# A change to a kernel

A Trainium2 kernel in Tile for eight cores. Each change is traced through the code before it is run; then its result is given, and at the end why.

## The inputs

From the reference program:

~~~python
D_MODEL = 1024
BATCH = 1
SEQ = 512
DEPTH = 1
EPS = 1e-6
SSM_EXPAND = 2
D_INNER = SSM_EXPAND * D_MODEL
SSM_HEAD_DIM = 64
N_SSM_HEADS = D_INNER // SSM_HEAD_DIM
N_SSM_GROUPS = 4
D_STATE = 128
SSM_CONV = 4
SSM_CHUNK = 128
CONV_DIM = D_INNER + 2 * N_SSM_GROUPS * D_STATE
D_SC = D_MODEL
SC_CONV = 3
N_ATT_HEADS = 16
ATT_HEAD_DIM = 64
ATT_V_DIM = 64
Q_LORA = 384
KV_LORA = 256
N_IDX_HEADS = 8
D_IDX = 64
TOPK_MAX = 256
Q_BLOCK = 128
ATT_SCALE = ATT_HEAD_DIM ** -0.5
IDX_SCALE = (N_IDX_HEADS * D_IDX) ** -0.5
N_EXPERT_GROUPS = 4
EXPERTS_PER_GROUP = 4
N_EXPERTS = N_EXPERT_GROUPS * EXPERTS_PER_GROUP
D_EXPERT = 512
TOP_K_EXPERTS = 2
SPLIT_SIZES = (D_INNER, CONV_DIM, N_SSM_HEADS,
               D_SC, D_SC, D_SC,
               Q_LORA, KV_LORA, D_IDX, N_IDX_HEADS,
               D_MODEL, D_MODEL, D_MODEL)
SPLIT_POINTS = tuple(int(v) for v in np.cumsum(SPLIT_SIZES)[:-1])
N_IN = int(sum(SPLIT_SIZES))
F32 = jnp.float32
~~~

The reference program's inputs, by name, type and shape, before any split over the cores:

~~~text
x: bfloat16 [1, 512, 1024]
norm1_g: bfloat16 [1, 1024]
w_in: bfloat16 [1, 1024, 12008]
ssm_conv_w: bfloat16 [1, 4, 3072]
ssm_conv_b: bfloat16 [1, 3072]
ssm_dt_bias: bfloat16 [1, 32]
ssm_a_log: bfloat16 [1, 32]
ssm_d: bfloat16 [1, 32]
ssm_norm_g: bfloat16 [1, 2048]
ssm_w_out: bfloat16 [1, 2048, 1024]
sc_conv_w: bfloat16 [1, 3, 1024]
sc_w_out: bfloat16 [1, 1024, 1024]
att_q_norm_g: bfloat16 [1, 384]
att_kv_norm_g: bfloat16 [1, 256]
idx_k_norm_g: bfloat16 [1, 64]
att_w_uq: bfloat16 [1, 384, 16, 64]
idx_w_q: bfloat16 [1, 384, 8, 64]
att_w_uk: bfloat16 [1, 16, 64, 256]
att_w_uv: bfloat16 [1, 16, 256, 64]
att_w_out: bfloat16 [1, 1024, 1024]
mix_w_out: bfloat16 [1, 1024, 1024]
norm2_g: bfloat16 [1, 1024]
moe_w_group: bfloat16 [1, 1024, 4]
moe_b_group: bfloat16 [1, 4]
moe_w_expert: bfloat16 [1, 1024, 16]
moe_b_expert: bfloat16 [1, 16]
moe_w_gate: bfloat16 [1, 16, 1024, 512]
moe_w_up: bfloat16 [1, 16, 1024, 512]
moe_w_down: bfloat16 [1, 16, 512, 1024]
final_norm_g: bfloat16 [1024]
~~~

## The kernel

This version passes the check below. Parts that the changes do not touch are left out, as marked.

~~~python
from concourse import mybir
import concourse.bass as bass
from concourse.masks import make_identity
AF = mybir.ActivationFunctionType
ALU = mybir.AluOpType
AX = mybir.AxisListType
bf = mybir.dt.bfloat16
f16 = mybir.dt.float16
f32 = mybir.dt.float32
G = [list(range(8))]
ALL = ("core_a", "core_b", "hbm")
EPS = 1e-6
DBG = None
def input_shard_spec():
    return {
        "sc_conv_w": (None, None, ALL),
        "ssm_d": (None, ALL),
        "moe_w_gate": (None, ALL, None, None),
        "moe_w_up": (None, ALL, None, None),
        "moe_w_down": (None, ALL, None, None),
    }
def kernel(tc, ins, outs):
# ... lines 23 to 25 left out
    V, S, P, T, D = nc.vector, nc.scalar, nc.gpsimd, nc.tensor, nc.sync
    W = ins["w_in"]
    def dbg(name, ap):
        if DBG is None:
            return
        t = nc.dram_tensor(name, list(ap.shape), ap.dtype)
        DBG[name] = 1
        D.dma_start(out=t[tuple(slice(None) for _ in ap.shape)], in_=ap)
    def exchange(dst, src, **kw):
        with tc.collective(replica_groups=G, shared_outs=[dst], sems=1) as cc:
            (recv,) = cc.sems
            inc = cc.remote_dma_broadcast_einops(dst, src, remote_sem=recv, **kw)
            cc.wait_inc(recv, inc, acquire=[dst])
    with tc.sbuf_pool(name="ov", bufs=1) as ov, tc.sbuf_pool(name="sb", bufs=1) as pool, \
            tc.sbuf_pool(name="wk", bufs=2) as wk, tc.psum_pool(name="ps", bufs=4) as pp, tc.manual_schedule(engines={mybir.EngineType.SP, mybir.EngineType.Pool}):
        def psum(tag, dt=f32, n=512):
            return pp.tile([128, n], dt, name="ps_" + tag, tag=tag, bufs=dict(p=3, l=2, t=2, o=1)[tag])
        def psa(dt=f32, n=512, tag="p"):
            return psum(tag, dt, n)
        def psb(dt=f32, n=512):
            return psum("l", dt, n)
        def sb(shape, dt, name, tag=None):
            if isinstance(tag, int):
                return ov.tile(shape, dt, name=name, offset=tag)
            return pool.tile(shape, dt, name=name, tag=tag or name)
        def tmpf(shape=(128, 512), dt=f32):
            return wk.tile(list(shape), dt, name="tmpf", tag="tmpf", bufs=6)
        def urgent():
            g = tc.high_priority()
            g.__enter__()
            return lambda: g.__exit__(None, None, None)
        def after(dma, ins):
            tc.add_manual_dep(dma.ins, ins.ins.name, mybir.DependencyInfo(
                mybir.DependencyClass.Sync, mybir.DependencyReason.DATA), reason="bulk load behind an exchange")
# ... lines 60 to 62 left out
        S.dma_start(out=g1[:], in_=ins["norm1_g"][0:1, :].to_broadcast([64, 1024]))
# ... lines 64 to 68 left out
        hi, lo = slice(64, 128), slice(0, 64)
        def wcols(t, at, off, n, step):
            return D.dma_start(out=t[:, :, at:at + n],
                        in_=W[0, :, bass.ds(step + off, n)].rearrange("(k p) n -> p k n", p=128))
# ... lines 73 to 89 left out
        P.dma_start(out=prm[8:12, :], in_=cw[0, :, bass.ds((pid // 2) * 128 + 2048, 128)])
        P.dma_start(out=prm[12:16, :], in_=cw[0, :, bass.ds((pid // 2) * 128 + 2560, 128)])
# ... lines 92 to 99 left out
        def rstd(dst, ss, inv, n, np_=slice(0, 128)):
            V.tensor_scalar(out=dst, in0=ss, scalar1=inv, scalar2=EPS, op0=ALU.mult, op1=ALU.add)
            P.tensor_tensor(out=dst, in0=dst, in1=mhalf[np_].to_broadcast([np_.stop - np_.start, n]), op=ALU.pow)
# ... lines 103 to 116 left out
        def send(n, dst, src, **kw):
            inc = cc.remote_dma_broadcast_einops(dst, src, remote_sem=cc.sems[n], **kw)
            cc.wait_inc(cc.sems[n], inc, acquire=[dst])
# ... lines 120 to 128 left out
        for hl in range(2):
# ... lines 130 to 134 left out
        P.dma_start(out=prm[16:18, :], in_=cb[0, bass.ds(pid * 256, 256)].rearrange("(j p) -> j p", p=128))
        P.dma_start(out=prm[18:19, :], in_=cb[0:1, bass.ds((pid // 2) * 128 + 2048, 128)])
        P.dma_start(out=prm[19:20, :], in_=cb[0:1, bass.ds((pid // 2) * 128 + 2560, 128)])
        P.dma_start(out=prm[20:23, :], in_=ins["sc_conv_w"][0])
        P.dma_start(out=prm[23:39, :], in_=ins["ssm_norm_g"][0].rearrange("(j p) -> j p", p=128))
# ... lines 140 to 146 left out
        for hl in range(2):
# ... lines 148 to 162 left out
        P.affine_select(out=cmask[64:128, :], in_=cmask[64:128, :], compare_op=ALU.is_ge, fill=-1e30, base=192,
                        pattern=[[-1, 704]], channel_multiplier=1)
        P.affine_select(out=cmask[0:64, :], in_=cmask[0:64, :], compare_op=ALU.is_ge, fill=-1e30, base=448,
                        pattern=[[-1, 704]], channel_multiplier=1)
        tri = sb([128, 128], f32, "tri")
        P.affine_select(out=tri[:], in_=ones32[:], compare_op=ALU.is_ge, fill=0.0, base=0,
                        pattern=[[1, 128]], channel_multiplier=-1)
        P.iota(iota[:], pattern=[[1, 128]], base=-1024, channel_multiplier=0, allow_small_or_imprecise_dtypes=True)
        dtx = sb([128, 3, 32], f32, "dtx")
        V.tensor_tensor(out=dtx[hi, 0], in0=pl[hi, 328:360], in1=gkv[hi, 320:352], op=ALU.add)
        V.tensor_scalar(out=dtx[hi, 1], in0=dtx[hi, 0], scalar1=-1.0, scalar2=None, op0=ALU.mult)
        V.tensor_tensor(out=dtx[hi, 1], in0=dtx[hi, 1], in1=dtx[hi, 0], op=ALU.min)
        widx = sb([128, 8], f32, "widx")
        V.tensor_scalar(out=widx[hi], in0=pl[hi, 320:328], scalar1=512.0 ** -0.5, scalar2=None, op0=ALU.mult)
        V.tensor_scalar(out=widx[lo], in0=pl[lo, 384:392], scalar1=512.0 ** -0.5, scalar2=None, op0=ALU.mult)
# ... lines 178 to 180 left out
        V.scalar_tensor_tensor(out=knf[hi], in0=pl[hi, 256:320], scalar=rsl[hi, 0:1], in1=gkv[hi, 256:320],
                               op0=ALU.mult, op1=ALU.mult)
        kst = sb([128, 2, 2, 64], f16, "kst")
        V.tensor_copy(kst[hi, 0], knf[hi].unsqueeze(1).to_broadcast([64, 2, 64]))
        V.tensor_tensor(out=kst[hi, 1], in0=knf[hi].unsqueeze(1).to_broadcast([64, 2, 64]), in1=kst[hi, 0], op=ALU.subtract)
        kvf = tmpf([128, 256])
        V.scalar_tensor_tensor(out=kvf[hi], in0=pl[hi, 0:256], scalar=rsl[hi, 1:2], in1=gkv[hi, 0:256],
                               op0=ALU.mult, op1=ALU.mult)
        kvs = tmpf([128, 2, 256], f16)
        V.tensor_copy(kvs[hi, 0, :], kvf[hi])
        V.tensor_tensor(out=kvs[hi, 1, :], in0=kvf[hi], in1=kvs[hi, 0, :], op=ALU.subtract)
# ... lines 192 to 194 left out
        for hl in range(2):
# ... lines 196 to 203 left out
        V.scalar_tensor_tensor(out=cqf[:], in0=pl[lo, 0:384], scalar=rsl[lo, 2:3], in1=gq[:], op0=ALU.mult, op1=ALU.mult)
        cqs = tmpf([64, 2, 384], f16)
        V.tensor_copy(cqs[:, 0, :], cqf[:])
        V.tensor_tensor(out=cqs[:, 1, :], in0=cqf[:], in1=cqs[:, 0, :], op=ALU.subtract)
        pt = psum("t", f16, 384)
        for hl in range(2):
# ... lines 210 to 214 left out
        S.activation(dtx[hi, 1], dtx[hi, 1], AF.Ln, bias=ones32[hi, 0:1])
        dd = sb([128, 2, 32], f32, "dd")
        V.scalar_tensor_tensor(out=dd[hi, 0], in0=dtx[hi, 0], scalar=0.0, in1=dtx[hi, 1], op0=ALU.max, op1=ALU.add)
        V.scalar_tensor_tensor(out=dd[hi, 1], in0=dd[hi, 0], scalar=-1.0, in1=dtx[hi, 2], op0=ALU.mult, op1=ALU.mult)
# ... lines 219 to 225 left out
        after(D.dma_start(out=wqi[:], in_=ins["idx_w_q"][0].rearrange("(k p) h d -> p k (h d)", p=128)), gate_h)
        after(wcols(wS, 256, 4096, 128, (pid // 2) * 128), gate_h)
        wuq = sb([128, 3, 1024], bf, "wuq", 14976)
        after(D.dma_start(out=wuq[:], in_=ins["att_w_uq"][0].rearrange("(k p) h d -> p k (h d)", p=128)), gate_kv)
# ... lines 230 to 236 left out
        wuv = sb([128, 16, 2, 64], bf, "wuv", 77824)
# ... lines 238 to 241 left out
        for h in range(2):
            D.dma_start(out=g2[h * 64:h * 64 + 64, :],
                        in_=ins["norm2_g"][0:1, h * 512:h * 512 + 512].to_broadcast([64, 512]))
            D.dma_start(out=gf[h * 64:h * 64 + 64, :],
                        in_=ins["final_norm_g"][h * 512:h * 512 + 512].unsqueeze(0).to_broadcast([64, 512]))
            D.dma_start(out=x2own[h * 64:h * 64 + 64, :],
                        in_=ins["x"][0, bass.ds(pid * 64, 64), h * 512:h * 512 + 512])
# ... lines 249 to 251 left out
        br = sb([128, 20], bf, "br")
        D.dma_start(out=br[:, 0:4], in_=ins["moe_b_group"][0:1, :].to_broadcast([128, 4]))
        D.dma_start(out=br[:, 4:20], in_=ins["moe_b_expert"][0:1, :].to_broadcast([128, 16]))
        def wfull(src, n, name, at):
            t = sb([128, n, 1024], bf, name, at)
            for j in range(0, n, 2):
                D.dma_start(out=t[:, j:j + 2, :],
                            in_=ins[src][0, j * 128:(j + 2) * 128, :].rearrange("(k p) n -> p k n", p=128))
            return t
        def proj(wt, off, gates=(None, None)):
            ps = psum("p")
            i = 0
            for hl in range(2):
                for k in range(8):
                    m = T.matmul(ps[:], wt[:, k, off:off + 128], hA[:, :, hl, k, :], start=(i == 0), stop=(i == 15))
                    if k == 0 and gates[hl] is not None:
                        after(m, gates[hl])
                    i += 1
            return ps
        def conv_silu(ps, taps, bias, dst):
            u = tmpf()
            S.activation(u[:], ps[:], AF.Identity, scale=hpar[:, taps[3]:taps[3] + 1], bias=hpar[:, bias:bias + 1])
            yield
            for j in range(1, 4):
                V.scalar_tensor_tensor(out=u[:, j:512], in0=ps[:, 0:512 - j], scalar=hpar[:, taps[3 - j]:taps[3 - j] + 1],
                                       in1=u[:, j:512], op0=ALU.mult, op1=ALU.add)
                yield
            th = tmpf()
            S.activation(th[:], u[:], AF.Tanh)
            yield
            V.scalar_tensor_tensor(out=dst, in0=th[:], scalar=1.0, in1=u[:], op0=ALU.add, op1=ALU.mult)
            yield
        def chain(*gens):
            for g in gens:
                yield from g
        def run(g, n=None):
            while n is None or n > 0:
                try:
                    next(g)
                except StopIteration:
                    return
                n = None if n is None else n - 1
        xsT = sb([128, 2, 512], f32, "xsT", 135168)
        BT = sb([128, 512], f32, "BT")
        CT = sb([128, 512], f32, "CT")
# ... lines 297 to 300 left out
        T.transpose(pt[:, 0:39], prm[:], idb[0:39, 0:39])
        par = sb([128, 39], f32, "par")
        V.tensor_copy(par[:], pt[:, 0:39])
        hpar = sb([128, 20], f32, "hpar")
        V.tensor_scalar(out=hpar[:], in0=par[:, 0:20], scalar1=0.5, scalar2=None, op0=ALU.mult)
        cv0 = conv_silu(ps_x0, [0, 2, 4, 6], 16, xsT[:, 0, :])
        run(cv0, 2)
        done = urgent()
        pqi = psum("l")
        for h in range(8):
            i = 0
            for hl in range(2):
                for k in range(3):
                    for b0 in (0, 64):
                        pe_qi = T.matmul(pqi[b0:b0 + 64, h * 64:(h + 1) * 64], wqi[:, k, h * 64:(h + 1) * 64],
                                 cqT[:, hl, k, :], start=(i == 0), stop=(i == 5), skip_group_check=True)
                    i += 1
        stk = sb([128, 8, 64], f16, "stk")
        stkf = stk[:].rearrange("p a b -> p (a b)")
        S.activation(stkf, pqi[:], AF.Copy)
        V.tensor_tensor(out=stkf[64:128], in0=pqi[64:128, :], in1=stkf[64:128], op=ALU.subtract)
        done()
        run(cv0, 1)
        score = sb([128, 256], f32, "score")
        V.tensor_copy(score[:], cmask[:, bass.ds(448 - pid * 64, 256)])
        ps_x1 = proj(wS, 128, (None, pe_qi))
        def dots(hp):
            done = urgent()
            pd = psum("l")
            for j in range(2):
                h = hp * 2 + j
                for idx in range(2):
                    for half in range(2):
                        T.matmul(pd[half * 64:half * 64 + 64, j * 256:(j + 1) * 256], stk[:, h, :],
                                 kvA[:, half * 4:half * 4 + 4, idx, :], start=(idx == 0), stop=(idx == 1),
                                 skip_group_check=True)
            rl = tmpf()
            S.activation(rl[:], pd[:], AF.Relu)
            for j in range(2):
                h = hp * 2 + j
                V.scalar_tensor_tensor(out=score[:], in0=rl[:, j * 256:(j + 1) * 256], scalar=widx[:, h:h + 1],
                                       in1=score[:], op0=ALU.mult, op1=ALU.add)
            done()
        for hp in range(4):
            dots(hp)
            if hp < 2:
                run(cv0, 1)
        dbg("d_score", score[:])
        run(cv0)
        cv1 = conv_silu(ps_x1, [1, 3, 5, 7], 17, xsT[:, 1, :])
        top = sb([128, 128], f32, "top")
        work = sb([128, 256], f32, "work")
        def topk():
            cur = score
            for r in range(16):
                with tc.high_priority():
                    V.max(out=top[:, r * 8:(r + 1) * 8], in_=cur[:])
                yield
                if r < 15:
                    with tc.high_priority():
                        V.match_replace(out=work[:], in_to_replace=top[:, r * 8:(r + 1) * 8], in_values=cur[:], imm_value=-3e38)
                    cur = work
                    yield
        tk_gen = topk()
        def weave(a, b):
            for _ in b:
                run(a, 1)
        def att_q():
            pqT = psum("l")
            for m in range(8):
                i = 0
                for hl in range(2):
                    for k in range(3):
                        T.matmul(pqT[:, m * 64:(m + 1) * 64], wuq[:, k, m * 128:(m + 1) * 128], cqT[:, hl, k, :],
                                 start=(i == 0), stop=(i == 5))
                        i += 1
            S.activation(qsf[:, 0], pqT[:], AF.Copy)
            yield
            V.tensor_tensor(out=qsf[:, 1], in0=pqT[:], in1=qsf[:, 0], op=ALU.subtract)
            yield
        qs = sb([128, 2, 8, 64], f16, "qs", "T2a")
        qsf = qs[:].rearrange("p a b c -> p a (b c)")
        ql = sb([128, 2, 2, 8, 2, 64], f16, "ql", 90112)
        def q_lat(rt, par_):
            pl_ = psum("l")
            b0 = par_ * 64
            for hp in range(8):
                for hl in range(2):
                    T.matmul(pl_[:, hp * 64:(hp + 1) * 64], wuk[b0:b0 + 64, hp, rt * 128:(rt + 1) * 128],
                             qs[b0:b0 + 64, hl, hp, :], start=(hl == 0), stop=(hl == 1))
            plv = pl_[:].rearrange("p (a b) -> p a b", a=8)
            S.activation(ql[:, rt, 0, :, par_, :], plv, AF.Copy)
            yield
            V.tensor_tensor(out=ql[:, rt, 1, :, par_, :], in0=plv, in1=ql[:, rt, 0, :, par_, :], op=ALU.subtract)
            yield
        idd = sb([64, 8], f32, "idd")
# ... lines 397 to 401 left out
        def dt_part():
# ... lines 403 to 406 left out
            for c in range(4):
                T.matmul(ps[:, c * 8:c * 8 + 8], ddA[:, 2 * c:2 * c + 2, :].rearrange("p a b -> p (a b)"), idd[:],
                         start=True, stop=True)
            V.tensor_copy(ddk[:].rearrange("p a b -> p (a b)"), ps[:, 0:32])
            yield
            ps = psum("t", f32, 64)
            T.matmul(ps[:, 0:16], tri[:], ddk[:, :, 4:8], start=True, stop=True)
            T.matmul(ps[:, 16:32], ones32[:], ddk[:, :, 4:8], start=True, stop=True)
            V.tensor_copy(cs[:].rearrange("p a b -> p (a b)"), ps[:, 0:16])
            V.tensor_copy(cend[:].rearrange("p a b -> p (a b)"), ps[:, 16:32])
            yield
            V.tensor_tensor(out=dte[:], in0=cend[:], in1=cs[:], op=ALU.subtract)
            S.activation(dte[:], dte[:], AF.Exp)
            S.activation(dend[:], cend[:], AF.Exp)
            yield
        zs = sb([128, 2, 512], f32, "zs", 139264)
        def zpart(j, ps):
            th = tmpf()
            S.activation(th[:], ps[:], AF.Tanh, scale=0.5)
            yield
            V.scalar_tensor_tensor(out=zs[:, j, :], in0=th[:], scalar=1.0, in1=ps[:], op0=ALU.add, op1=ALU.mult)
            yield
        kvt = sb([128, 2, 4, 256], f16, "kvt", 153600)
        def kv_tok():
            for hl in range(2):
                pt = psum("t", f16, 1024)
                for kt in range(4):
                    for rt in range(2):
                        for b in range(2):
                            T.transpose(pt[b * 64:b * 64 + 64, kt * 256 + rt * 128:kt * 256 + rt * 128 + 128],
                                        kvA[:, 2 * kt + b, 2 + 2 * hl + rt, :], id16[:])
                S.activation(kvt[:, hl].rearrange("p a b -> p (a b)"), pt[:], AF.Copy)
                yield
        ps_B = proj(wS, 256, (pe_qi, None))
        weave(tk_gen, cv1)
        run(tk_gen, 2)
        aq = att_q()
        run(aq, 1)
        ps_C = proj(wS, 384)
        weave(tk_gen, chain(aq, conv_silu(ps_B, [8, 9, 10, 11], 18, BT[:])))
        run(tk_gen, 2)
        ql00, ql01, ql10, ql11 = q_lat(0, 0), q_lat(0, 1), q_lat(1, 0), q_lat(1, 1)
        run(ql00, 1)
        run(ql01, 1)
        ps_z = proj(wS, 512)
        weave(tk_gen, chain(ql00, ql01, conv_silu(ps_C, [12, 13, 14, 15], 19, CT[:])))
        run(tk_gen, 2)
        run(ql10, 1)
        run(ql11, 1)
        ps_z1 = proj(wS, 640)
        wao = wfull("att_w_out", 8, "wao", 49152)
        weave(tk_gen, chain(ql10, ql11, zpart(0, ps_z)))
        wso = wfull("ssm_w_out", 16, "wso", 0)
        run(tk_gen, 3)
        dtp = dt_part()
        run(dtp, 2)
        ps_s0 = proj(wX, 0)
        weave(tk_gen, chain(zpart(1, ps_z1), dtp))
        for _ in kv_tok():
            pass
        ps_s1 = proj(wX, 128)
        run(tk_gen)
        scc = tmpf()
        S.activation(scc[:], ps_s0[:], AF.Copy)
        vp = sb([128, 514], f32, "vp")
        V.memset(vp[:, 0:2], 0.0)
        V.tensor_tensor(out=vp[:, 2:514], in0=scc[:], in1=ps_s1[:], op=ALU.mult)
        id232 = sb([128, 2, 2, 64], f32, "id232")
        V.tensor_copy(id232[:], id32[:].rearrange("p (a t) -> p a t", a=2).unsqueeze(2).to_broadcast([128, 2, 2, 64]))
        idsh = sb([128, 128], f32, "idsh")
        V.memset(idsh[:], 0.0)
# ... lines 478 to 480 left out
        def selw(idn, a):
            return (id232 if idn is id32 else id216)[:, a].rearrange("p a b -> p (a b)")
        done = urgent()
        pt = psum("t")
        for a in range(2):
            T.matmul(pt[:, a * 128:(a + 1) * 128], selw(id32, a), top[:], start=True, stop=True)
        done()
        ps_s2 = proj(wX, 256)
        done = urgent()
        tab = tmpf([128, 256])
        V.tensor_copy(tab[:], pt[:, 0:256])
        cand = sb([128, 129], f32, "cand")
        V.tensor_tensor(out=cand[:, 0:127], in0=tab[:, 0:127], in1=tab[:, 254:127:-1], op=ALU.min)
# ... lines 494 to 496 left out
        V.tensor_reduce(out=thr[:], in_=cand[:], axis=AX.X, op=ALU.max)
        V.tensor_scalar(out=thr[:], in0=thr[:], scalar1=-1e29, scalar2=None, op0=ALU.max)
        ctr = sb([128, 2], f32, "ctr")
        gt = tmpf([128, 256])
        V.tensor_scalar(out=gt[:], in0=score[:], scalar1=thr[:, 0:1], scalar2=0.0, op0=ALU.is_gt, op1=ALU.add, accum_out=ctr[:, 0:1])
        eq = tmpf([128, 256])
        V.tensor_scalar(out=eq[:], in0=score[:], scalar1=thr[:, 0:1], scalar2=0.0, op0=ALU.is_equal, op1=ALU.add, accum_out=ctr[:, 1:2])
        pc = psum("t", f32, 2)
        for a in range(2):
            T.matmul(pc[:, 0:1], selw(id32, a), ctr[:, 0:1], start=(a == 0), stop=False)
        T.matmul(pc[:, 0:1], idsh[:], ctr[:, 1:2], start=False, stop=True)
        pos = tmpf([128, 256])
        V.tensor_tensor_scan(out=pos[:], data0=eq[:], data1=eq[:], initial=0.0, op0=ALU.add, op1=ALU.bypass)
        base = sb([128, 1], f32, "base")
        V.tensor_copy(base[:], pc[:, 0:1])
        V.tensor_scalar(out=pos[:], in0=pos[:], scalar1=base[:, 0:1], scalar2=128.0, op0=ALU.add, op1=ALU.is_le)
        V.tensor_tensor(out=eq[:], in0=eq[:], in1=pos[:], op=ALU.mult)
        sel = sb([128, 256], f16, "sel")
        V.tensor_tensor(out=sel[:], in0=eq[:], in1=gt[:], op=ALU.add)
        pm = psum("l")
        for a in range(2):
            T.matmul(pm[:, a * 256:(a + 1) * 256], selw(id16, a), sel[:], start=True, stop=True)
        mneg = sb([128, 512], f32, "mneg", "T2a")
        V.tensor_scalar(out=mneg[:], in0=pm[:], scalar1=1e30, scalar2=-1e30, op0=ALU.mult, op1=ALU.add)
# ... lines 521 to 526 left out
        def side():
# ... lines 528 to 530 left out
            for c2 in range(2):
# ... lines 532 to 536 left out
                for c in range(2 * c2, 2 * c2 + 2):
                    V.tensor_tensor(out=xdt[:, c], in0=pt[:, (c % 2) * 256:(c % 2) * 256 + 256].rearrange("p (h d) -> p h d", h=4),
                                    in1=ddk[:, c, 0:4].unsqueeze(2).to_broadcast([128, 4, 64]), op=ALU.mult)
                yield
            P.tensor_tensor(out=xde[:, 0:3], in0=xdt[:, 0:3],
                            in1=dte[:, 0:3, :].unsqueeze(3).to_broadcast([128, 3, 4, 64]), op=ALU.mult)
            Bk = sb([128, 3, 128], f32, "Bk", 126976)
            pt = psum("p")
            for c in range(3):
                T.transpose(pt[:, c * 128:(c + 1) * 128], BT[:, c * 128:(c + 1) * 128], id32[:])
            S.activation(Bk[:].rearrange("p a b -> p (a b)"), pt[:, 0:384], AF.Copy)
            yield
            cbm = sb([128, 4, 128], f32, "cbm")
            ps = psum("p")
            for c in range(4):
                T.matmul(ps[:, c * 128:(c + 1) * 128], BT[:, c * 128:(c + 1) * 128], CT[:, c * 128:(c + 1) * 128],
                         start=True, stop=True)
            V.tensor_tensor(out=cbm[:], in0=ps[:].rearrange("p (a b) -> p a b", a=4),
                            in1=tri[:].unsqueeze(1).to_broadcast([128, 4, 128]), op=ALU.mult)
            yield
            vc = tmpf()
            S.activation(vc[:], vp[:, 2:514], AF.Copy, scale=par[:, 22:23])
            for j in range(2):
                V.scalar_tensor_tensor(out=vc[:], in0=vp[:, j:j + 512], scalar=par[:, 20 + j:21 + j], in1=vc[:],
                                       op0=ALU.mult, op1=ALU.add)
            V.tensor_tensor(out=us[:, :, 0, :], in0=vc[:].rearrange("p (s t) -> p s t", s=8),
                            in1=ps_s2[:].rearrange("p (s t) -> p s t", s=8), op=ALU.mult)
            yield
            for c in range(3):
                ps = psum("p", f32, 256)
                T.matmul(ps[:, 0:256], Bk[:, c, :], xde[:, c].rearrange("p a b -> p (a b)"), start=True, stop=True)
                psv = ps[:, 0:256].rearrange("p (a b) -> p a b", a=4)
                if c == 0:
                    V.tensor_copy(st[:, 0], psv)
                else:
                    V.tensor_tensor(out=st[:, c], in0=st[:, c - 1],
                                    in1=dend[:, c, :].unsqueeze(2).to_broadcast([128, 4, 64]), op=ALU.mult)
                    V.tensor_tensor(out=st[:, c], in0=st[:, c], in1=psv, op=ALU.add)
            yield
            def decay(h):
                dec = ov.tile([128, 512], f32, name="dec%d" % h, offset=81920 + (h % 2) * 4096)
                Cd = ov.tile([128, 512], f32, name="Cd%d" % h, offset=81920 + (h % 2) * 4096 + 2048)
                ps = psum("p")
                for c in range(4):
                    T.matmul(ps[:, c * 128:(c + 1) * 128], ddk[:, c, 4 + h:5 + h].to_broadcast([128, 128]), tri[:],
                             start=True, stop=True)
                for c in range(4):
                    V.tensor_scalar(out=dec[:, c * 128:(c + 1) * 128], in0=ps[:, c * 128:(c + 1) * 128],
                                    scalar1=cs[:, c, h:h + 1], scalar2=0.0, op0=ALU.subtract, op1=ALU.min)
                S.activation(dec[:], dec[:], AF.Exp)
                P.tensor_tensor(out=dec[:], in0=dec[:], in1=cbm[:].rearrange("p a b -> p (a b)"), op=ALU.mult)
                S.activation(Cd[:], ps[:], AF.Exp)
                P.tensor_tensor(out=Cd[:], in0=Cd[:], in1=CT[:], op=ALU.mult)
                return dec, Cd
            for j in range(2):
                dcs = []
                for h2 in range(2):
                    dcs.append(decay(2 * j + h2))
                    yield
                    ps = proj(wX, 384 + (2 * j + h2) * 128) if 2 * j + h2 < 3 else None
                    if ps is not None:
                        S.activation(us[:, :, 1 + 2 * j + h2, :], ps[:].rearrange("p (s t) -> p s t", s=8), AF.Tanh, scale=0.5)
                    yield
                ps = psum("p")
                for c in range(4):
                    cs_ = slice(c * 128, (c + 1) * 128)
                    for h2 in range(2):
                        T.matmul(ps[h2 * 64:h2 * 64 + 64, cs_], xdt[:, c, 2 * j + h2, :], dcs[h2][0][:, cs_],
                                 start=True, stop=(c == 0), skip_group_check=True)
                    if c > 0:
                        for h2 in range(2):
                            T.matmul(ps[h2 * 64:h2 * 64 + 64, cs_], st[:, c - 1, 2 * j + h2, :], dcs[h2][1][:, cs_],
                                     start=False, stop=True, skip_group_check=True)
                yt = tmpf()
                V.scalar_tensor_tensor(out=yt[:], in0=xsT[:, j, :], scalar=dskip[:, j:j + 1], in1=ps[:],
                                       op0=ALU.mult, op1=ALU.add)
                V.scalar_tensor_tensor(out=ygs[:, :, j, :], in0=yt[:].rearrange("p (s t) -> p s t", s=8), scalar=0.5,
                                       in1=zs[:, j, :].rearrange("p (s t) -> p s t", s=8), op0=ALU.mult, op1=ALU.mult)
                yield
            exchange(ygA[:], ygs[:], rearrange="R p S a f -> S p R a f")
            exchange(uA[:], us[:], rearrange="R p S a f -> S p R a f")
            wco = wfull("sc_w_out", 8, "wco", 32768)
            yield
            yield
            done = urgent()
            ygf = ygA[:].rearrange("p r a t -> p (r a) t")
            sq = sb([128, 16, 64], f32, "sq", 81920)
            S.activation(sq[:], ygf, AF.Square)
            pg = psum("p", f32, 4)
            for g in range(4):
                for k in range(4):
                    T.matmul(pg[0:64, g:g + 1], sq[:, g * 4 + k, :], ones32[:, 0:1], start=(k == 0), stop=(k == 3),
                             skip_group_check=True)
            ssg = sb([64, 4], f32, "ssg")
            V.tensor_scalar(out=ssg[:], in0=pg[0:64, 0:4], scalar1=1.0 / 512, scalar2=EPS, op0=ALU.mult, op1=ALU.add)
            P.tensor_tensor(out=ssg[:], in0=ssg[:], in1=mhalf[0:64].to_broadcast([64, 4]), op=ALU.pow)
            ygn = sb([128, 16, 64], f32, "ygn", 135168)
            P.tensor_tensor(out=ygn[:], in0=ygf, in1=par[:, 23:39].unsqueeze(2).to_broadcast([128, 16, 64]), op=ALU.mult)
            done()
            yield
            done = urgent()
            dg = sb([64, 4, 64], f32, "dg")
            V.tensor_tensor(out=dg[:], in0=id32[0:64, 0:64].unsqueeze(1).to_broadcast([64, 4, 64]),
                            in1=ssg[:].unsqueeze(2).to_broadcast([64, 4, 64]), op=ALU.mult)
            pg = psum("p", f32, 256)
            T.matmul(pg[:, 0:256], ones32[0:64, :], dg[:].rearrange("p a b -> p (a b)"), start=True, stop=True)
            V.tensor_tensor(out=ygn[:].rearrange("p (g k) t -> p g k t", g=4), in0=ygn[:].rearrange("p (g k) t -> p g k t", g=4),
                            in1=pg[:, 0:256].rearrange("p (g t) -> p g t", g=4).unsqueeze(2).to_broadcast([128, 4, 4, 64]), op=ALU.mult)
            done()
            yield
            with tc.high_priority():
                yg2 = split(ygn[:], "yg2", 139264)
            yield
            rY = tmpf([128, 8, 64])
            for _ in outproj(wso, lambda k: yg2[:, :, k, :], 16, "pp", rY):
                yield
            V.scalar_tensor_tensor(out=mg[:], in0=uA[:, :, 1, :], scalar=1.0, in1=rY[:],
                                   op0=ALU.add, op1=ALU.mult)
            u2 = split(uA[:, :, 0, :], "u2", 110592)
            yield
            tmp = tmpf([128, 8, 64])
            for _ in outproj(wco, lambda k: u2[:, :, k, :], 8, "pp", tmp):
                yield
            V.scalar_tensor_tensor(out=tmp[:], in0=uA[:, :, 2, :], scalar=1.0, in1=tmp[:],
                                   op0=ALU.add, op1=ALU.mult)
            V.tensor_tensor(out=mg[:], in0=mg[:], in1=tmp[:], op=ALU.add)
            yield
        def split(src, name, tag):
            t = sb([128, 2] + list(src.shape[1:]), f16, name, tag)
            S.activation(t[:, 0], src, AF.Copy)
            V.tensor_tensor(out=t[:, 1], in0=src, in1=t[:, 0], op=ALU.subtract)
            return t
        def outproj(w, rhs, n, banks, res):
            pss = [psum(t) for t in banks]
            for dt in range(8):
                at = dt % 4 * 128
                for k in range(n):
                    T.matmul(pss[dt // 4][:, at:at + 128], w[:, k, dt * 128:(dt + 1) * 128], rhs(k),
                             start=(k == 0), stop=(k == n - 1), skip_group_check=True)
                if dt % 4 == 3:
                    pv = pss[dt // 4][:].rearrange("p (a x t) -> p a x t", a=4, x=2)
                    rv = res[:, dt - 3:dt + 1, :]
                    S.activation(rv, pv[:, :, 1, :], AF.Copy)
                    V.tensor_tensor(out=rv, in0=rv, in1=pv[:, :, 0, :], op=ALU.add)
                if dt % 2:
                    yield
        mg = sb([128, 8, 64], f32, "mg", "x_own")
        po = psum("o")
        def attention():
            def logits(hp):
                pl = psum("l")
                i = 0
                for rt in range(2):
                    for (a, b) in ((0, 0), (0, 1), (1, 0)):
                        T.matmul(pl[:], ql[:, rt, a, hp].rearrange("p a b -> p (a b)"), kvA[:, :, 2 + 2 * b + rt, :],
                                 start=(i == 0), stop=(i == 5))
                        i += 1
                lg = tmpf()
                V.scalar_tensor_tensor(out=lg[:], in0=pl[:], scalar=0.125, in1=mneg[:], op0=ALU.mult, op1=ALU.add)
                mx = wk.tile([128, 1], f32, name="mx", tag="mx", bufs=2)
                V.tensor_reduce(out=mx[:], in_=lg[:], axis=AX.X, op=ALU.max, negate=True)
                sm = wk.tile([128, 1], f32, name="sm", tag="sm", bufs=2)
                S.activation(lg[:], lg[:], AF.Exp, bias=mx[:, 0:1], accum_out=sm[:])
                return lg, sm
            def probs(lg, sm):
                V.reciprocal(sm[:], sm[:])
                pr = wk.tile([128, 2, 512], f16, name="pr", tag="pr", bufs=2)
                S.activation(pr[:, 0], lg[:], AF.Copy, scale=sm[:, 0:1])
                V.scalar_tensor_tensor(out=pr[:, 1], in0=lg[:], scalar=sm[:, 0:1], in1=pr[:, 0], op0=ALU.mult, op1=ALU.subtract)
                return pr
            pend = logits(0)
            yield
            for hp in range(8):
                pr = probs(*pend)
                if hp < 7:
                    pend = logits(hp + 1)
                yield
                if hp % 2 == 0:
                    pT = ov.tile([128, 2, 4, 256], f16, name="pT%d" % hp, offset=98304 + (hp // 2 % 2) * 4096)
                pt = psum("t", f16, 1024)
                for hl in range(2):
                    for kt in range(4):
                        T.transpose(pt[:, hl * 512 + kt * 128:hl * 512 + (kt + 1) * 128], pr[:, hl, kt * 128:(kt + 1) * 128], id16[:])
                S.activation(pT[:, :, :, (hp % 2) * 128:(hp % 2) * 128 + 128],
                             pt[:].rearrange("p (x a b) -> p x a b", x=2, a=4), AF.Copy)
                yield
                if hp % 2 == 1:
                    ps = psum("t")
                    for rt in range(2):
                        i = 0
                        for (a, b) in ((0, 0), (0, 1), (1, 0)):
                            for kt in range(4):
                                T.matmul(ps[:, rt * 256:rt * 256 + 256], kvt[:, a, kt, rt::2], pT[:, b, kt, :],
                                         start=(i == 0), stop=(i == 11), skip_group_check=True)
                                i += 1
                    psv = ps[:].rearrange("p (r n) -> p r n", r=2)
                    ol = tmpf([128, 2, 2, 256], f16)
                    S.activation(ol[:, 0], psv, AF.Copy)
                    V.tensor_tensor(out=ol[:, 1], in0=psv, in1=ol[:, 0], op=ALU.subtract)
                    yield
                    for h in range(hp * 2 - 2, hp * 2 + 2):
                        pa, c = h % 2, (h % 4) * 64
                        i = 0
                        for hl in range(2):
                            for rt in range(2):
                                T.matmul(po[pa * 64:pa * 64 + 64, (h // 2) * 64:(h // 2) * 64 + 64], wuv[:, h, rt, :],
                                         ol[:, hl, rt, c:c + 64], start=(i == 0), stop=(i == 3), skip_group_check=True)
                                i += 1
                    yield
        att = attention()
        sd = side()
        run(att, 1)
        run(sd, 4)
        while True:
            n = object()
            a = next(sd, n)
            b = next(att, n)
            if a is n and b is n:
                break
        wmx = wfull("mix_w_out", 8, "wmx", 65536)
        oT = split(po[:], "oT", 108544)
        tmp2 = tmpf([128, 8, 64])
        run(outproj(wao, lambda k: oT[:, :, k * 64:(k + 1) * 64], 8, "ll", tmp2))
        V.scalar_tensor_tensor(out=tmp2[:], in0=uA[:, :, 3, :], scalar=1.0, in1=tmp2[:],
                               op0=ALU.add, op1=ALU.mult)
        V.tensor_tensor(out=mg[:], in0=mg[:], in1=tmp2[:], op=ALU.add)
        mgs = sb([128, 2, 8, 64], f16, "mgs", 106496)
        V.tensor_scalar(out=mgs[:, 0], in0=mg[:], scalar1=0.5, scalar2=None, op0=ALU.mult)
        V.scalar_tensor_tensor(out=mgs[:, 1], in0=mg[:], scalar=0.5, in1=mgs[:, 0], op0=ALU.mult, op1=ALU.subtract)
        wgu = sb([128, 2, 2, 8, 512], bf, "wgu", 0)
        wd = sb([128, 2, 4, 1024], bf, "wd", 32768)
        for e in range(2):
            D.dma_start(out=wgu[:, 0, e], in_=ins["moe_w_gate"][0, e].rearrange("(k p) n -> p k n", p=128))
            D.dma_start(out=wgu[:, 1, e], in_=ins["moe_w_up"][0, e].rearrange("(k p) n -> p k n", p=128))
            D.dma_start(out=wd[:, e], in_=ins["moe_w_down"][0, e].rearrange("(k p) n -> p k n", p=128))
        px = psa()
        i = 0
        for r in range(8):
            for hl in range(2):
                for dh in range(2):
                    T.matmul(px[dh * 64:dh * 64 + 64, :], mgs[:, hl, r, :], wmx[:, r, dh * 512:(dh + 1) * 512],
                             start=(i == 0), stop=(i == 15), skip_group_check=True)
                i += 1
        x2 = sb([128, 512], f32, "x2", 98304)
        V.tensor_tensor(out=x2[:], in0=x2own[:], in1=px[:], op=ALU.add)
        dbg("d_x2", x2[:])
        def rownorm(src, name):
            ss = sb([128, 1], f32, "ss" + name)
            junk = tmpf([128, 1024], f16)
            S.activation(junk[:, 0:512], src, AF.Square, accum_out=ss[:])
            ps = psa(f32, 4)
            for a in range(2):
                T.matmul(ps[:, 0:1], selw(id32, a), ss[:], start=(a == 0), stop=(a == 1))
            rs = sb([128, 1], f32, "rs" + name)
            V.tensor_copy(rs[:], ps[:, 0:1])
            rstd(rs[:], rs[:], 1.0 / 1024, 1)
            return rs
        rs2 = rownorm(x2[:], "2")
        h2 = sb([128, 512], f32, "h2", "CT")
        V.scalar_tensor_tensor(out=h2[:], in0=x2[:], scalar=rs2[:, 0:1], in1=g2[:], op0=ALU.mult, op1=ALU.mult)
        h2s = sb([128, 2, 512], f16, "h2s", "cbm")
        V.tensor_copy(h2s[:, 0, :], h2[:])
        V.tensor_tensor(out=h2s[:, 1, :], in0=h2[:], in1=h2s[:, 0, :], op=ALU.subtract)
        h2T = sb([128, 2, 4, 2, 64], f16, "h2T", "BT")
        for hl in range(2):
            pt = psa(f16, 512)
            for j in range(4):
                T.transpose(pt[:, j * 128:(j + 1) * 128], h2s[:, hl, j * 128:(j + 1) * 128], id16[:])
            V.tensor_copy(h2T[:, hl].rearrange("p a b c -> p (a b c)"), pt[:])
        h2A = sb([128, 8, 512], f16, "h2A", 49152)
        cA = sb([128, 8, 16], f32, "cA")
        mcoll = tc.collective(replica_groups=G, shared_outs=[h2A[:], cA[:]], sems=2)
        mcc = mcoll.__enter__()
        inc_ = mcc.remote_dma_broadcast_einops(h2A[:], h2s[:, 0, :], remote_sem=mcc.sems[0], repeat="R p f -> S p R f")
        mcc.wait_inc(mcc.sems[0], inc_, acquire=[h2A[:]])
        ps = psum("t", f32, 20)
        i = 0
        for hl in range(2):
            for j in range(4):
                for dh in range(2):
                    for b0 in (0, 64):
                        T.matmul(ps[b0:b0 + 64, 0:20], h2T[:, hl, j, dh, :], wr[:, dh * 4 + j, :],
                                 start=(i == 0), stop=(i == 15), skip_group_check=True)
                    i += 1
        lr = sb([128, 20], f32, "lr")
        V.tensor_tensor(out=lr[:], in0=ps[:, 0:20], in1=br[:], op=ALU.add)
        ngm = sb([128, 1], f32, "ngm")
        V.tensor_reduce(out=ngm[:], in_=lr[:, 0:4], axis=AX.X, op=ALU.max, negate=True)
        ge = sb([128, 4], f32, "ge")
        gs = sb([128, 1], f32, "gs")
        S.activation(ge[:], lr[:, 0:4], AF.Exp, bias=ngm[:, 0:1], accum_out=gs[:])
        goff = sb([128, 4], f32, "goff")
        V.tensor_scalar(out=goff[:], in0=lr[:, 0:4], scalar1=ngm[:, 0:1], scalar2=0.0, op0=ALU.add, op1=ALU.is_ge)
        V.tensor_scalar(out=goff[:], in0=goff[:], scalar1=1e30, scalar2=-1e30, op0=ALU.mult, op1=ALU.add)
        el = sb([128, 16], f32, "el")
        V.tensor_tensor(out=el[:].rearrange("p (a b) -> p a b", a=4),
                        in0=lr[:, 4:20].rearrange("p (a b) -> p a b", a=4),
                        in1=goff[:].unsqueeze(2).to_broadcast([128, 4, 4]), op=ALU.add)
        t8 = sb([128, 8], f32, "t8")
        V.max(out=t8[:], in_=el[:])
        nm1 = sb([128, 1], f32, "nm1")
        V.tensor_scalar(out=nm1[:], in0=t8[:, 0:1], scalar1=-1.0, scalar2=None, op0=ALU.mult)
# ... lines 839 to 842 left out
        V.tensor_scalar(out=e2[:], in0=e2[:], scalar1=1.0, scalar2=gs[:, 0:1], op0=ALU.add, op1=ALU.mult)
        V.reciprocal(e2[:], e2[:])
        V.tensor_scalar(out=ee[:], in0=ee[:], scalar1=e2[:, 0:1], scalar2=None, op0=ALU.mult)
        comb = sb([128, 16], f32, "comb")
        V.scalar_tensor_tensor(out=comb[:], in0=el[:], scalar=t8[:, 1:2], in1=ee[:], op0=ALU.is_ge, op1=ALU.mult)
        dbg("d_comb", comb[0:64, :])
        inc_ = mcc.remote_dma_broadcast_einops(cA[:], comb[:], remote_sem=mcc.sems[1], repeat="R p f -> S p R f")
        mcc.wait_inc(mcc.sems[1], inc_, acquire=[cA[:]])
        mcoll.__exit__(None, None, None)
        tris = sb([64, 2, 64], f32, "tris")
        V.tensor_tensor(out=tris[:], in0=tri[0:64, 0:64].unsqueeze(1).to_broadcast([64, 2, 64]),
                        in1=id32[0:64, 0:64].unsqueeze(1).to_broadcast([64, 2, 64]), op=ALU.subtract)
        c2 = sb([128, 2, 8], f32, "c2")
        V.tensor_copy(c2[:], cA[:, :, bass.ds(pid * 2, 2)].rearrange("p r e -> p e r"))
        m2 = sb([128, 2, 8], f32, "m2")
        V.tensor_scalar(out=m2[:], in0=c2[:], scalar1=0.0, scalar2=None, op0=ALU.is_gt)
        ps = psum("t", f32, 32)
        T.matmul(ps[:, 0:16], tris[:].rearrange("p a b -> p (a b)"), m2[0:64].rearrange("p a b -> p (a b)"), start=True, stop=True)
        T.matmul(ps[:, 16:32], ones32[0:64, :], m2[0:64].rearrange("p a b -> p (a b)"), start=True, stop=True)
        pre = sb([128, 2, 2, 8], f32, "pre")
        V.tensor_copy(pre[:].rearrange("p a b c -> p (a b c)"), ps[:, 0:32])
        c16 = sb([128, 2, 8], f16, "c16")
        S.activation(c16[:], c2[:], AF.Copy)
        inc = sb([128, 2, 8], f32, "inc")
        for e in range(2):
            V.tensor_tensor_scan(out=inc[:, e], data0=pre[:, 1, e], data1=pre[:, 1, e], initial=0.0, op0=ALU.add, op1=ALU.bypass)
        slot = sb([128, 2, 8], f32, "slot")
        V.tensor_tensor(out=slot[:], in0=inc[:], in1=pre[:, 1], op=ALU.subtract)
        V.tensor_tensor(out=slot[:], in0=slot[:], in1=pre[:, 0], op=ALU.add)
        V.scalar_tensor_tensor(out=slot[:], in0=m2[:], scalar=-1024.0, in1=slot[:], op0=ALU.mult, op1=ALU.add)
        cnt = sb([1, 1], mybir.dt.int32, "cnt")
        V.tensor_tensor(out=cnt[:], in0=inc[0:1, 0, 7:8], in1=inc[0:1, 1, 7:8], op=ALU.max)
        oh = sb([128, 8, 2, 128], f16, "oh", 81920)
# ... lines 876 to 881 left out
        def experts(p):
# ... lines 883 to 888 left out
            for r in range(8):
                for j in range(4):
                    for dh in range(2):
                        k = dh * 4 + j
                        T.matmul(pgs[k // 2][:, (k % 2) * 256:(k % 2) * 256 + 256], h2A[dh * 64:dh * 64 + 64, r, j * 128:(j + 1) * 128],
                                 oh[dh * 64:dh * 64 + 64, r].rearrange("p a b -> p (a b)"), start=(r == 0 and k % 2 == 0), stop=(r == 7),
                                 skip_group_check=True)
            for q in range(4):
                dst = gT[:, 2 * q:2 * q + 2].rearrange("p a b c -> p (a b c)")
                if q % 2:
                    V.tensor_copy(dst, pgs[q][:])
                else:
                    S.activation(dst, pgs[q][:], AF.Copy)
            pt = psum("t", f16, 1024)
            for e in range(2):
# ... lines 904 to 909 left out
            V.tensor_copy(gts[:], pc[:, 0:2])
            S.activation(ohT[:].rearrange("p a b -> p (a b)"), pt[:], AF.Copy)
            for e in range(2):
                pg = psum("p")
                pu = psum("p")
                for i, pd in enumerate((pg, pu)):
                    for m in range(4):
                        for k in range(8):
                            T.matmul(pd[:, m * 128:(m + 1) * 128], wgu[:, i, e, k, m * 128:(m + 1) * 128], gT[:, k, e, :],
                                     start=(k == 0), stop=(k == 7))
                s1 = tmpf()
                S.activation(s1[:], pg[:], AF.Silu)
                V.tensor_tensor(out=hid[:, e].rearrange("p a b -> p (a b)"), in0=s1[:], in1=pu[:], op=ALU.mult)
            for e in range(2):
                for h in range(2):
# ... lines 925 to 930 left out
                    else:
                        S.activation(dst, ps[:], AF.Copy, scale=gts[:, e:e + 1])
            for dt in range(8):
                ps = psum("p")
# ... lines 935 to 940 left out
                elif dt % 2:
                    S.activation(dst, src, AF.Copy)
                else:
                    V.tensor_copy(dst, src)
# ... lines 945 to 952 left out
        for dh in range(2):
            for j in range(4):
                for r in range(8):
                    T.matmul(px[dh * 64:dh * 64 + 64, j * 128:(j + 1) * 128], moA[:, r, dh * 4 + j, :], idb[:],
                             start=(r == 0), stop=(r == 7), skip_group_check=True)
        x3 = sb([128, 512], f32, "x3", 126976)
        V.tensor_tensor(out=x3[:], in0=x2[:], in1=px[:], op=ALU.add)
        rs3 = rownorm(x3[:], "3")
        yo = sb([128, 512], bf, "yo", "T1")
        V.scalar_tensor_tensor(out=yo[:], in0=x3[:], scalar=rs3[:, 0:1], in1=gf[:], op0=ALU.mult, op1=ALU.mult)
# ... lines 963 to 968 left out
~~~

## The check

Each version is built for the chip and then run in the instruction-level simulator with its race detector on. The run must end, and the outputs must be finite and agree with the reference within bounds. A version can fail by a data race, a semaphore race, a deadlock, NaN or inf, wrong values, a read of memory that it has not written, or a refusal by the build. The simulator fills memory that was never written with NaN and refuses most reads of bytes that still belong to an earlier tile. Tile gives a tile its slot at its first write; tiles of one tag take their slots in the order in which the code first writes them, while other ready work may be reordered; a deadlock over slots is found when the kernel is built. The race detector takes semaphore waits and drains, with what follows from them, as order. Queue order serves between TensorE's matmuls and transposes, except in the row-tile case below; on another engine it does not order a compute instruction's write after an earlier compute instruction's read, whatever the distance. It also counts as data races, when nothing orders them, two engines on one PSUM bank and 32-partition quadrant, reads included; two matmuls from different row tiles of one tiling mode into one bank and quadrant; and two Pool instructions in which different Q7 cores both read or both write the same 16 partitions, the cores being counted from each operand's start partition. A wait on an engine's compute instruction covers its earlier compute instructions. Most reads of SBUF or PSUM bytes last written under another tensor's name are refused, padding included.

## Change 1, to the kernel above

~~~diff
--- before.py
+++ after.py
@@ -616,12 +616,13 @@
             exchange(ygA[:], ygs[:], rearrange="R p S a f -> S p R a f")
             exchange(uA[:], us[:], rearrange="R p S a f -> S p R a f")
             wco = wfull("sc_w_out", 8, "wco", 32768)
-            yield
-            yield
+            yield "X"
             done = urgent()
             ygf = ygA[:].rearrange("p r a t -> p (r a) t")
             sq = sb([128, 16, 64], f32, "sq", 81920)
             S.activation(sq[:], ygf, AF.Square)
+            ygn = sb([128, 16, 64], f32, "ygn", 135168)
+            P.tensor_tensor(out=ygn[:], in0=ygf, in1=par[:, 23:39].unsqueeze(2).to_broadcast([128, 16, 64]), op=ALU.mult)
             pg = psum("p", f32, 4)
             for g in range(4):
                 for k in range(4):
@@ -630,8 +631,6 @@
             ssg = sb([64, 4], f32, "ssg")
             V.tensor_scalar(out=ssg[:], in0=pg[0:64, 0:4], scalar1=1.0 / 512, scalar2=EPS, op0=ALU.mult, op1=ALU.add)
             P.tensor_tensor(out=ssg[:], in0=ssg[:], in1=mhalf[0:64].to_broadcast([64, 4]), op=ALU.pow)
-            ygn = sb([128, 16, 64], f32, "ygn", 135168)
-            P.tensor_tensor(out=ygn[:], in0=ygf, in1=par[:, 23:39].unsqueeze(2).to_broadcast([128, 16, 64]), op=ALU.mult)
             done()
             yield
             done = urgent()
@@ -704,13 +703,38 @@
                 S.activation(pr[:, 0], lg[:], AF.Copy, scale=sm[:, 0:1])
                 V.scalar_tensor_tensor(out=pr[:, 1], in0=lg[:], scalar=sm[:, 0:1], in1=pr[:, 0], op0=ALU.mult, op1=ALU.subtract)
                 return pr
+            def pair(hp, pT):
+                ps = psum("t")
+                for rt in range(2):
+                    i = 0
+                    for (a, b) in ((0, 0), (0, 1), (1, 0)):
+                        for kt in range(4):
+                            T.matmul(ps[:, rt * 256:rt * 256 + 256], kvt[:, a, kt, rt::2], pT[:, b, kt, :],
+                                     start=(i == 0), stop=(i == 11), skip_group_check=True)
+                            i += 1
+                psv = ps[:].rearrange("p (r n) -> p r n", r=2)
+                ol = tmpf([128, 2, 2, 256], f16)
+                S.activation(ol[:, 0], psv, AF.Copy)
+                V.tensor_tensor(out=ol[:, 1], in0=psv, in1=ol[:, 0], op=ALU.subtract)
+                yield 'O%d' % hp
+                for h in range(hp * 2 - 2, hp * 2 + 2):
+                    pa, c = h % 2, (h % 4) * 64
+                    i = 0
+                    for hl in range(2):
+                        for rt in range(2):
+                            T.matmul(po[pa * 64:pa * 64 + 64, (h // 2) * 64:(h // 2) * 64 + 64], wuv[:, h, rt, :],
+                                     ol[:, hl, rt, c:c + 64], start=(i == 0), stop=(i == 3), skip_group_check=True)
+                            i += 1
+                yield 'V%d' % hp
             pend = logits(0)
             yield
             for hp in range(8):
                 pr = probs(*pend)
                 if hp < 7:
                     pend = logits(hp + 1)
-                yield
+                yield 'P%d' % hp
+                if hp % 2 == 0 and hp:
+                    yield from pair(hp - 1, pT)
                 if hp % 2 == 0:
                     pT = ov.tile([128, 2, 4, 256], f16, name="pT%d" % hp, offset=98304 + (hp // 2 % 2) * 4096)
                 pt = psum("t", f16, 1024)
@@ -719,40 +743,22 @@
                         T.transpose(pt[:, hl * 512 + kt * 128:hl * 512 + (kt + 1) * 128], pr[:, hl, kt * 128:(kt + 1) * 128], id16[:])
                 S.activation(pT[:, :, :, (hp % 2) * 128:(hp % 2) * 128 + 128],
                              pt[:].rearrange("p (x a b) -> p x a b", x=2, a=4), AF.Copy)
-                yield
-                if hp % 2 == 1:
-                    ps = psum("t")
-                    for rt in range(2):
-                        i = 0
-                        for (a, b) in ((0, 0), (0, 1), (1, 0)):
-                            for kt in range(4):
-                                T.matmul(ps[:, rt * 256:rt * 256 + 256], kvt[:, a, kt, rt::2], pT[:, b, kt, :],
-                                         start=(i == 0), stop=(i == 11), skip_group_check=True)
-                                i += 1
-                    psv = ps[:].rearrange("p (r n) -> p r n", r=2)
-                    ol = tmpf([128, 2, 2, 256], f16)
-                    S.activation(ol[:, 0], psv, AF.Copy)
-                    V.tensor_tensor(out=ol[:, 1], in0=psv, in1=ol[:, 0], op=ALU.subtract)
-                    yield
-                    for h in range(hp * 2 - 2, hp * 2 + 2):
-                        pa, c = h % 2, (h % 4) * 64
-                        i = 0
-                        for hl in range(2):
-                            for rt in range(2):
-                                T.matmul(po[pa * 64:pa * 64 + 64, (h // 2) * 64:(h // 2) * 64 + 64], wuv[:, h, rt, :],
-                                         ol[:, hl, rt, c:c + 64], start=(i == 0), stop=(i == 3), skip_group_check=True)
-                                i += 1
-                    yield
+                yield 'T%d' % hp
+            yield from pair(7, pT)
         att = attention()
         sd = side()
-        run(att, 1)
+        run(att, 3)
         run(sd, 4)
-        while True:
-            n = object()
-            a = next(sd, n)
-            b = next(att, n)
-            if a is n and b is n:
+        at = None
+        for at in sd:
+            if at == "X":
                 break
+            print(at, next(att, None))
+        tail = tc.manual_schedule(engines={mybir.EngineType.PE, mybir.EngineType.DVE, mybir.EngineType.Activation})
+        tail.__enter__()
+        for g, n in ((att, 1), (sd, 1), (att, 2), (sd, 1), (att, 1), (sd, 1), (att, 3), (sd, 1), (att, 1), (sd, 1), (att, 1), (sd, 1), (att, 1), (sd, 9)):
+            for _ in range(n):
+                print(g is att, next(g, "end"))
         wmx = wfull("mix_w_out", 8, "wmx", 65536)
         oT = split(po[:], "oT", 108544)
         tmp2 = tmpf([128, 8, 64])
@@ -763,6 +769,7 @@
         mgs = sb([128, 2, 8, 64], f16, "mgs", 106496)
         V.tensor_scalar(out=mgs[:, 0], in0=mg[:], scalar1=0.5, scalar2=None, op0=ALU.mult)
         V.scalar_tensor_tensor(out=mgs[:, 1], in0=mg[:], scalar=0.5, in1=mgs[:, 0], op0=ALU.mult, op1=ALU.subtract)
+        tail.__exit__(None, None, None)
         wgu = sb([128, 2, 2, 8, 512], bf, "wgu", 0)
         wd = sb([128, 2, 4, 1024], bf, "wd", 32768)
         for e in range(2):
~~~

### Trace

1. Diff by hunk.
   - Side, after the exchanges: two bare yields become one `yield "X"`. The Pool multiply into `ygn` (offset 135168) moves ahead of the `pg` matmuls and the `ssg` pow.
   - Attention: the odd-`hp` block becomes generator `pair(hp, pT)` (tag `t`, `tmpf`, bank `po`), run after `P%d` of the next even `hp`, and for 7 at the end.
   - Driver: `run(att, 3)`; a loop until "X"; then `tail`, a manual schedule of PE, DVE and Activation, with a fixed table of steps.
   - `tail.__exit__` comes after `mgs`.

2. Yields of `att`. They are: the bare one, P0, T0, P1, T1, P2, O1, V1, T2, P3, T3, P4, O3, V3, T4, P5, T5, P6, O5, V5, T6, P7, T7, O7, V7. That is 25. `run(att, 3)` ends at T0.

3. Yields of `sd` up to "X". The printed lines give two in the `c2` loop, one after `Bk` and one after `cbm`, which `run(sd, 4)` consumes. Then come `vc`, `st` and five for each `j`, which is 12, then "X". Lines 528-530 and 532-536 are left out and are taken to hold no yield. The loop therefore advances `att` 12 times, from P1 to T4.

4. Does the table finish both generators? The `att` counts are 1+2+1+3+1+1+1 = 10: P5; T5, P6; O5; V5, T6, P7; T7; O7; V7. The last `po` matmuls are traced before the V7 yield, so `split(po[:], ...)` finds every head. After "X" side yields 3, then 4 from `outproj(wso, ...)`, 1 after `u2`, 4 from `outproj(wco, ...)` and 1 final, in all 13. The table gives 6 + 9 = 15, and `next(g, "end")` absorbs the surplus. Nothing is dropped, and `mg` is complete before `tmp2` is added.

5. Does `pair` read the right `pT`? At hp=2 the call `pair(1, pT)` evaluates its argument before `pT = ov.tile(...)` is reached, so it gets pT0, with both halves written at T0 and T1. At hp=4 it gets pT2, at hp=6 pT4, and the final call gets pT6. The heads `range(hp * 2 - 2, hp * 2 + 2)` are 0-3, 4-7, 8-11 and 12-15. With hp=5 traced by hand, `h // 2` is 4, 4, 5, 5 and c is 0, 64, 128, 192, as before.

6. pT overlays. Each takes 2*4*256*2 = 4096 bytes: pT0 and pT4 at 98304, pT2 and pT6 at 102400. pT4 is first written at T4, after O3 and long after O1, the last reader of pT0. pT6 is written at T6, after O5, and pT2 was last read at O3. `ql` ends at 90112 + 8192 = 98304, so it does not overlap.
   pT0 is now traced before side's first six steps, where earlier it followed them. Could a tile those steps use lie at 98304? The printed offsets there (`Bk` 126976, `xsT` 135168) do not. The places of `xdt`, `xde` and `st` are in left-out lines, so this remains open and carries no verdict.

7. Rotating tags under the later pair.
   - `pr` (2 slots): pr6 is made at P6 and read at T6; pr7 is made at P7, after T6. At most one is waiting.
   - `sm`: `probs(*pend)` precedes `logits(hp + 1)`, so two are enough.
   - `t` (2 slots): each `pt` is emptied by the Activation copy in its own step, and each `ps` of `pair` by Activation and DVE before the O yield.
   - `l`: each `pl` is read at once into `lg`.
   - `po` keeps its single slot throughout.

8. Can fixed order in the tail deadlock on `tmpf` (6 slots)? At "X" only lg5 is live. P5 adds lg6; P6 adds lg7; O5 adds ol5, read at V5. rY arrives after P7, then ol7, then `tmp`, then `tmp2`. Never more than four are live, and each release stands earlier in code than the allocation needing it.
   For `p` (3 slots): `pg`, `pg`, then two banks of `outproj`. The second bank is first written at dt=4, and no attention step takes `p`. Each `pg` is read by DVE in its own side step. With every engine in code order and every wait pointing backwards in the code, no cycle arises. The slot question closes.

9. Moved `ygn` multiply. It reads `ygf`, whose data is ordered by `cc.wait_inc(recv, inc, acquire=[dst])` inside `exchange`, and `par`, written by DVE before. All are SBUF, legal for Pool. Its bytes 135168 to 139264 are those of `xsT`, last read by the `yt` instruction at j=1, before "X"; Tile orders the overlay on that reader. The following Pool instruction, the `ssg` pow, works on `ssg` and `mhalf`. It starts at partition 0, as `ygn` does, so by the Trainium skill's GPSIMD page the same core serves the same 16 partitions in both. The later DVE rescaling of `ygn` depends on both Pool writes.

10. Does Pool order now cause a cycle? Pool issues `ygn`, then the pow. The pow waits for DVE's `ssg`, which waits for PE's `pg`, which waits for Activation's `sq`. None of these waits for anything after the pow, and `ygn` itself waits only for the exchange and older readers. There is no loop.

11. PSUM accumulation in `po`. Groups in one bank and quadrant run one after the other on PE, each with four matmuls and `start=(i == 0)`. The Trainium skill's PSUM page says that a first matmul clears bits and not data, so finished heads keep their values. Interleaved `outproj` matmuls go to `p` banks, which are other tiles. All these contract over 128 partitions, so no differing row tiles meet. The reads of `po` by Activation and DVE in `split` touch one tile, whose bank accesses Tile serializes.

12. Other overlays in the tail. `wmx` (65536 to 81920) overlaps `wuv` at 77824, and its DMAs are traced after V7, the last reader. `oT` is 108544 to 110592 and `mgs` 106496 to 108544, clear of pT6, which ends at 106496. `u2` begins at 110592. `wgu` at 0 follows the last `wso` reader, and Tile holds it for that.

13. Nesting. `tail` opens inside the outer schedule of SP and Pool. Whether the inner set adds to or replaces the outer is not printed. Either way dependencies and slots are tracked as above, so no fault is derived.

14. Forecast: the counts come out exactly and no read loses its writer. The riskiest new access is the early write of pT0 at 98304, of which only the printed offsets are clear; the riskiest printed one is `pair` reading the preceding pT, closed by `yield from pair(hp - 1, pT)` standing before the reassignment. The version is expected to pass, with doubt left for the nested schedule and the unseen offsets.

Verdict before the run: it passes the check (chance of passing: 80 in 100).

### Result

The version passed the check.

## Why change 1 passed

A near version read memory that it had not written, or went out of bounds:

~~~text
concourse.bass_interp.WorkerFailure: Worker process crashed during simulation: 2 (exit code 1), 3 (exit code 1), 4 (exit code 1), 5 (exit code 1), 6 (exit code 1)
Worker 2 raised RuntimeError: Attempt to read data for psum tensor ps_o_1006 (id: 34) accessed memory that's potentially conflicting with
- ps_o_205 (line 42, id: 3)
(The other workers' errors are in this exception's `raised`, and on stderr.)
~~~

From that version to this one:

~~~diff
--- before.py
+++ after.py
@@ -748,5 +748,5 @@
         att = attention()
         sd = side()
-        run(att, 1)
+        run(att, 3)
         run(sd, 4)
         at = None
@@ -757,5 +757,5 @@
         tail = tc.manual_schedule(engines={mybir.EngineType.PE, mybir.EngineType.DVE, mybir.EngineType.Activation})
         tail.__enter__()
-        for g, n in ((att, 1), (sd, 1), (att, 1), (att, 1), (sd, 1), (att, 1), (sd, 1), (att, 2), (att, 1),(sd, 1), (att, 1), (sd, 1), (att, 1), (sd, 1), (att, 1), (sd, 8), (att, 1)):
+        for g, n in ((att, 1), (sd, 1), (att, 2), (sd, 1), (att, 1), (sd, 1), (att, 3), (sd, 1), (att, 1), (sd, 1), (att, 1), (sd, 1), (att, 1), (sd, 9)):
             for _ in range(n):
                 print(g is att, next(g, "end"))
~~~

The weakest place is a count done by hand. The passing kernel drained both generators with `if a is n and b is n:`. The change replaces that with a fixed table, and nothing checks that it reaches the end of `att`.

`attention` has 25 yields, the last being `yield 'V%d' % hp` for 7. The advances are 3 from `run(att, 3)`, 12 from the side loop before `yield "X"`, and 10 from the table: 3+12+10 = 25. So the `po` matmuls for heads 12 to 15 are traced before `oT = split(po[:], "oT", 108544)`.

The near version had `run(att, 1)` and 11 attention steps in its table: 1+12+11 = 24. It stops at `O7`, so those matmuls are never issued and, with `(h // 2) * 64`, columns 384 to 511 of `po` stay unwritten.

Tag `o` has one slot, and the message refuses a read of `ps_o_1006` over memory still belonging to `ps_o_205`. The message names no instruction; the one printed reader of `po` is `split`. The deciding rule is the check's: most reads of SBUF or PSUM bytes last written under another tensor's name are refused.

The side generator cannot fall short: it needs 13 yields after "X" and the table gives 15, with `next(g, "end")` absorbing the rest.

The trace in hindsight. The forecast was right. Step 4 decided it, using the yield list of step 2 and the 12 advances of step 3: the table brings `att` to V7 before `split` reads `po`. 

Step 3 rested on left-out lines, assuming no yield in them. The near run supports that: one more such yield would have given it 25 advances and completed `po`. Step 6 left open where `xdt`, `xde` and `st` lie against the early pT0, and step 13 left open how the nested schedule combines with the outer one; the pass shows that neither makes a fault in the simulator, but not where those tiles lie, how the two schedules combine, or what the chip would do.

To carry over. When a loop that drains generators is replaced by a fixed table of steps, add up every advance, including those made before the table, and check that the generator's last writes are traced before the tile is read.
